# A change to a kernel

A Trainium2 kernel in raw Bass. Each change is traced through the code before it is run; then its result is given, and at the end why.

## The inputs

From the reference program:

~~~python
D_MODEL = 1024
BATCH = 1
SEQ = 1024
DEPTH = 1
DEC_BATCH = 8
DEC_SEQ = 1
PAST_LEN = 1024
PAGE_SIZE = 128
HEAD_DIM = 64
H_FOX = 6
H_SB = 6
FOX_W = H_FOX * HEAD_DIM
SB_W = H_SB * HEAD_DIM
D_LRU = D_MODEL - FOX_W - SB_W
LRU_BLOCKS = 4
LRU_BW = D_LRU // LRU_BLOCKS
LRU_C = 8.0
LRU_CONV = 4
D_FF = 2816
FFN_CONV = 3
Q_BLOCK = 128
DN_ALPHA = (2 * DEPTH) ** 0.25
DN_BETA = (8 * DEPTH) ** -0.25
LN_EPS = 1e-5
FGATE_BIAS = 3.0
IN_SIZES = (FOX_W, FOX_W, FOX_W, H_FOX, SB_W, SB_W, SB_W, D_LRU, D_LRU)
IN_SCALES = (1.0, 1.0, DN_BETA, 1.0, 1.0, 1.0, DN_BETA, 1.0, 1.0)
IN_SPLITS = tuple(int(v) for v in np.cumsum(IN_SIZES)[:-1])
kernel_name = "hybrid_fox_sb_rglru_step"
~~~

The reference program's inputs, by name, type and shape:

~~~text
x_prompt: float32 [1, 1024, 1024]
x_sample: float32 [8, 1, 1024]
cache_fox_k: float32 [1, 80, 128, 6, 64]
cache_fox_v: float32 [1, 80, 128, 6, 64]
cache_fox_logf: float32 [1, 80, 128, 6]
cache_sb_k: float32 [1, 80, 128, 6, 64]
cache_sb_v: float32 [1, 80, 128, 6, 64]
state_lru_h: float32 [1, 8, 256]
state_lru_conv: float32 [1, 8, 3, 256]
state_ffn_conv: float32 [1, 8, 2, 2816]
page_table: int32 [8, 8]
c_prompt: float32 [1, 1024]
c_sample: float32 [8, 1024]
w_ada: float32 [1, 1024, 6144]
b_ada: float32 [1, 6144]
w_in: float32 [1, 1024, 2822]
b_fgate: float32 [1, 6]
w_lru_conv: float32 [1, 4, 256]
b_lru_conv: float32 [1, 256]
w_rgate: float32 [1, 4, 64, 64]
b_rgate: float32 [1, 256]
w_igate: float32 [1, 4, 64, 64]
b_igate: float32 [1, 256]
lru_lambda: float32 [1, 256]
w_out: float32 [1, 1024, 1024]
ln1_g: float32 [1, 1024]
ln1_b: float32 [1, 1024]
w_up: float32 [1, 1024, 5632]
w_ffn_conv: float32 [1, 3, 2816]
b_ffn_conv: float32 [1, 2816]
w_down: float32 [1, 2816, 1024]
ln2_g: float32 [1, 1024]
ln2_b: float32 [1, 1024]
~~~

## The kernel

This version passes the check below. Parts that the changes do not touch are left out, as marked.

~~~python
import concourse.bass as bass
from concourse import mybir
from concourse.alu_op_type import AluOpType as ALU
from contextlib import ExitStack
F32 = mybir.dt.float32
F32R = mybir.dt.float32r
I32 = mybir.dt.int32
BF16 = mybir.dt.bfloat16
ACT = mybir.ActivationFunctionType
AX = mybir.AxisListType
ds = bass.ds
P = 128
def hybrid_step(nc, i, o):
    SEQ, D = i["x_prompt"].shape[1:]
    NB = i["x_sample"].shape[0]
    TOK = SEQ + NB
    NCH = 3
    CH = TOK // NCH
    KT = D // P
# ... lines 20 to 27 left out
    FT = DFF // P
# ... lines 29 to 38 left out
    with ExitStack() as ctx:
# ... lines 40 to 55 left out
        acts_raw = stR.enter_context(nc.sbuf_tensor("acts_raw", [P, KT, TOK], F32))
# ... lines 57 to 64 left out
        w_raw = sb("w_raw", [P, 4, KT, P])
# ... lines 66 to 195 left out
        HT = 2 * QC
        HK = KT // 2
# ... lines 198 to 203 left out
        u_a = sb9("u_a", [P, TOK])
        u_c = sb9("u_c", [P, TOK])
        u_p = sb9("u_p", [P, HT])
        u_b = sb9("u_b", [P, HT])
# ... lines 208 to 211 left out
        t_raw = st9.enter_context(nc.sbuf_tensor("t_raw", [P, 3, HK, HT], F32))
        g_raw = st9.enter_context(nc.sbuf_tensor("g_raw", [P, 2, 2, TOK], F32))
        st9.close()
        t4_raw = acts_raw[:, 0:HK, HT:TOK]
# ... lines 216 to 305 left out
        t_s = sem("t_s")
# ... lines 307 to 312 left out
        s_sum = sem("s_sum")
        w_c = sem("w_c")
        w_s = sem("w_s")
        u_pm = sem("u_pm")
        d_pm = sem("d_pm")
        d_ev = sem("d_ev")
        a_sn = sem("a_sn")
        v_c = sem("v_c")
        v_g = sem("v_g")
        u_d = sem("u_d")
        u_k = sem("u_k")
        u_g_ = sem("u_g_")
        u_h = sem("u_h")
        u_l = sem("u_l")
        y_b = sem("y_b")
        y_t = sem("y_t")
# ... lines 329 to 416 left out
        at = PRE
# ... lines 418 to 436 left out
        order = [("k", 0)]
# ... lines 438 to 453 left out
        AFTER = {16: "bias", 18: "kf", 19: "peak", 21: "level", 24: "own", 26: "vf", SB_Z + 2: "tail",
                 LATE + 8: "ks", LATE + 11: "vs", X1_AT + 9: "lru"}
# ... lines 456 to 468 left out
        at = PRE
# ... lines 470 to 513 left out
        PRE_Y = 3
# ... lines 515 to 519 left out
        def q4(ap):
            return ap.rearrange("p (j n) -> p j n", n=QC)
        def chunk_cols(j):
            return slice(j * QC, j * QC + QP)
        def tile_cols(tt):
            at = tt * P // QP * QC + tt * P % QP
            return slice(at, at + P)
# ... lines 527 to 538 left out
            return KT // 2 * (n // KT) + n % (KT // 2), n // (KT // 2) % 2
        A0_BANK = {3: 0, 0: 1, 2: 2, 1: 3}
        B0_BANK = {0: 4, 3: 5, 2: 6, 1: 7}
        P0_AT = {(0, 3): 1, (0, 0): 2, (0, 2): 3, (1, 0): 4, (1, 3): 5, (1, 2): 6}
        def acc(role, p):
# ... lines 544 to 553 stand in the diff
            for name in products(p) if p < FT else ("D0", "D1", "D2", "D3"):
                Q[p, name] = len(Q)
                if name[0] == "D":
                    n_d += 1
                    DONE[p, name] = 4 * n_d
                else:
                    n_u += 1
                    DONE[p, name] = 4 + n_u
        BY_Q = list(Q)
        def x_at(p, name):
            return BY_Q[Q[p, name] + 4] if Q[p, name] + 4 < len(BY_Q) else None
        def raw_of(p, name):
            at = 2 * (p % 2)
            if name[0] == "D" and p < FT:
                return w_raw[:, at + int(name[1]) % 2, 0:HK]
            if name[0] == "D":
                k, h = int(name[1]) // 2, int(name[1]) % 2
                return w_gated[:, k, 512 * h:512 * h + 512].rearrange("p (k n) -> p k n", n=P)
            return {"A11": w_raw[:, at, 0:HK], "A12": w_raw[:, at, HK:KT], "S4": w_raw[:, at, HK:KT], "A21": w_raw[:, at + 1, 0:HK],
                    "S2": s_blocks[:, 1], "S1": s_blocks[:, 0],
                    "S3": w_raw[:, at + 1, 0:HK], "A22": w_raw[:, at + 1, HK:KT]}[name]
# ... lines 575 to 581 stand in the diff
                n = int(name[1]) - 1
                return t_hi[:, n], t_lo[:, n]
            k, t = {"A11": (first, 0), "A12": (second, 0), "S4": (second, HT), "A22": (first, HT)}[name]
            return acts_hi[:, k, t:t + HT], acts_lo[:, k, t:t + HT]
        block = ctx.enter_context(nc.Block())
# ... lines 587 to 604 left out
        def _(sp):
# ... lines 606 to 618 left out
            sp.dma_start(x_rows[:, :, 0:D // 2], xv[:, :, 0:D // 2]).then_inc(s_x[0], 16)
# ... lines 620 to 622 left out
            for h in range(2):
                t = slice(h * TT // 2, (h + 1) * TT // 2)
                sp.dma_start(x_rows[:, t, D // 2:D], xv[:, t, D // 2:D]).then_inc(s_x[1 + h], 16)
# ... lines 626 to 650 left out
            def ring_free(n):
                if n < NRING:
                    sp.wait_ge(s_ko, 1)
                elif n - NRING < NKEYS:
# ... lines 655 to 701 left out
            def mix_load(t0, t1, half, done):
                cols = slice(SEQ // 2 * half, SEQ // 2 * half + SEQ // 2)
# ... lines 704 to 723 left out
                    sp.wait_ge(n_r, 6 * (n - 2) + 6)
                sp.dma_start(x_tile[:, n % 2], x_rows_d[:, tt]).then_inc(n_x[n % 2], 16)
            def pair_load(p):
                if p == 1:
                    sp.wait_ge(n_r, 6 * len(ORDER))
# ... lines 729 to 735 stand in the diff
            def down_load(p):
# ... lines 737 to 745 stand in the diff
            pair_load(2)
            for p in range(2, FT, 2):
                pair_load(p + 1)
                down_load(p)
                if p + 2 < FT:
                    pair_load(p + 2)
            sp.wait_ge(w_s, Q[FT - 2, "A22"] + 1)
            for k in range(2):
                sp.dma_start(w_last[:, k], w_down[:, FT - 2 + k]).then_inc(y_wl, 16)
            sp.wait_ge(u_pm, DONE[FT - 1, "S3"])
            sp.dma_start(ln2g[:], i["ln2_g"].to_broadcast([P, D])).then_inc(y_b, 16)
            sp.dma_start(ln2b[:], i["ln2_b"].to_broadcast([P, D])).then_inc(y_b, 16)
# ... lines 758 to 768 left out
            for c in range(2):
                half = slice(512 * c, 512 * c + 512)
# ... lines 771 to 782 left out
        def _(pool):
# ... lines 784 to 807 left out
            nc.gpsimd.memset(f_rk[:].bitcast(F32), 1.0).then_inc(s_fz, 1)
            G = nc.gpsimd
            for n in range(LASTC * KT):
                cols = chunk_cols(CHUNK[n // KT])
# ... lines 812 to 823 stand in the diff
                G.tensor_tensor(s_blocks[:, 1], s_blocks[:, 0], a11, ALU.subtract).then_inc(s_sum, 1)
                G.tensor_tensor(a21, a11, a21, ALU.subtract).then_inc(s_sum, 1)
                pool.wait_ge(s_sum, s0 + 3)
                pool.wait_ge(w_s, Q[p, "A12"] + 1)
                G.tensor_tensor(a12, a12, s_blocks[:, 1], ALU.subtract).then_inc(s_sum, 1)
# ... lines 829 to 834 left out
        def _(dve):
# ... lines 836 to 846 left out
            nc.vector.tensor_reduce(sel[:], ident[:].rearrange("p (j c) -> p c j", c=32)[:, 0:NC], AX.X, ALU.add)
# ... lines 848 to 859 left out
            def split(n):
# ... lines 861 to 867 left out
                V.tensor_tensor(w_lo[:, slot, :, 0:cols], w_raw[:, slot, :, 0:cols], w_hi[:, slot, :, 0:cols].bitcast(F32),
                                ALU.subtract).then_inc(s_wlo, 1)
            def mod_pair(fh):
# ... lines 871 to 875 left out
                k = slice(KT + KT // 2 * fh, KT + KT // 2 * (fh + 1))
                nc.vector.tensor_scalar(modT[:, k], modT[:, k], 1.0, None, ALU.add).then_inc(s_one, 1)
            for fh in range(2):
                mod_pair(fh)
                for n in range(KT * fh, KT * fh + KT):
# ... lines 881 to 887 left out
                    nc.vector.tensor_tensor(acts_lo[:, f, h * 512:h * 512 + 512], h_full[:, n % 2],
                                            acts_hi[:, f, h * 512:h * 512 + 512].bitcast(F32), ALU.subtract).then_inc(s_hlo, 1)
# ... lines 890 to 897 left out
            nc.vector.tensor_tensor(acts_lo[:, :, SEQ:TOK], hs_full[:], acts_hi[:, :, SEQ:TOK].bitcast(F32), ALU.subtract).then_inc(s_hs, 1)
# ... lines 899 to 902 left out
            def reduce(r):
# ... lines 904 to 910 left out
                V.tensor_reduce(scores[:, kind, NPG // 2 * half:NPG // 2 * half + NPG // 2, b],
                                pages.rearrange("p a (h d) -> p a h d", d=HD), AX.X, ALU.add).then_inc(s_kd, 1)
# ... lines 913 to 920 left out
            def gates_sum():
# ... lines 922 to 931 left out
                step(V.tensor_tensor(fparts[:, 1].bitcast(F32R), fcum, fparts[:, 0], ALU.subtract))
# ... lines 933 to 1010 left out
            def set_up():
# ... lines 1012 to 1019 left out
                V.tensor_reduce(d_grp[:], ident[0:R48, 0:R48].rearrange("p (b h) -> p b h", h=H), AX.X, ALU.add)
                V.tensor_reduce(d_head[:], ident[:].rearrange("p (g c) -> p c g", c=32)[:, 0:H], AX.X, ALU.add)
# ... lines 1022 to 1030 left out
            def decode_step(g):
# ... lines 1032 to 1038 left out
                if g == 17:
# ... lines 1040 to 1043 left out
                    dstep(V.tensor_reduce(sums[:, 0], z_fox.rearrange("p k n -> p n k"), AX.X, ALU.max))
# ... lines 1045 to 1052 left out
                if g == 20:
                    dve.wait_ge(s_pm, JOB["peak"] + 1)
                    V.tensor_copy(d_small[:, 1:2], ps_dense[0:R48, P:P + 1])
                    emptied("peak", V.tensor_reduce(d_small[:, 0:1], ps_dense[0:R48, 0:P + 1], AX.X, ALU.max, negate=True))
# ... lines 1057 to 1087 left out
            def take_set(name):
# ... lines 1089 to 1095 left out
                acc, new = d_acc[:, kind, 0:cols], ps_dense[:, 0:cols]
                if n % NPG == 0:
                    emptied(name, V.tensor_copy(acc, new))
                else:
                    emptied(name, V.tensor_tensor(acc, acc, new, ALU.add))
# ... lines 1101 to 1110 left out
            def conv_step(t, ks):
                xr, xc = XR_BUF[t], XC_BUF[t]
                if ks[0] == 0:
# ... lines 1114 to 1116 left out
                for k in ks:
# ... lines 1118 to 1123 left out
                if ks[-1] == 2:
                    V.tensor_copy(lru_cols[:, t, 0:3], xr[:, SEQ - 3:SEQ])
                    rstep(V.tensor_copy(lru_cols[:, t, 4 + NB:4 + 2 * NB], xr[:, SEQ:TOK]))
                    RV["conv", t] = rd
            def lru_step(g):
# ... lines 1129 to 1159 left out
                for t in range(LT):
# ... lines 1161 to 1164 left out
                    if g == NU + 2:
                        rstep(V.tensor_copy(acts_hi[:, 2 * WT + t], x))
                        rstep(V.tensor_tensor(acts_lo[:, 2 * WT + t], x, acts_hi[:, 2 * WT + t].bitcast(F32), ALU.subtract))
            def mix_low(n):
                t, qb, c = UNITS[HALVES[n]]
                half = slice(qb // 4 * 512, qb // 4 * 512 + 512)
# ... lines 1171 to 1174 left out
                V.tensor_tensor(acts_lo[:, t, half] if last else mix_lo[:], mix_lo[:].bitcast(F32), hi, ALU.subtract).then_inc(v_l, 1)
            def split_into(m, slot, round_, hi, lo, nk=KT):
# ... lines 1177 to 1179 left out
                V.tensor_tensor(lo, w_raw[:, slot, 0:nk], hi.bitcast(F32), ALU.subtract).then_inc(g_ws, 1)
# ... lines 1181 to 1184 left out
            for g in range(NU + V_LAG):
# ... lines 1186 to 1205 left out
                if g == NU - 5:
# ... lines 1207 to 1211 left out
                    V.tensor_tensor(acts_lo[:, 0:2 * WT, SEQ:TOK], d_out[:], acts_hi[:, 0:2 * WT, SEQ:TOK].bitcast(F32), ALU.subtract).then_inc(o_l, 1)
# ... lines 1213 to 1223 left out
            k1 = slice(4 * KT, 5 * KT)
# ... lines 1225 to 1242 left out
            def h2_hi(c, fs=range(KT)):
                cols = chunk_cols(CHUNK[c])
                for f in fs:
# ... lines 1246 to 1248 left out
                    if c == LASTC:
                        dve.wait_ge(n_hi, n + 1)
                        V.tensor_tensor(acts_lo[:, f, cols], h2_full[:, n % 2, 0:QP], acts_hi[:, f, cols].bitcast(F32), ALU.subtract).then_inc(n_lo2, 1)
# ... lines 1252 to 1254 left out
            def norm_tile(n, tt):
# ... lines 1256 to 1274 left out
                V.tensor_scalar(dst, x, st[:, 12:13], st[:, 15:16], ALU.subtract, ALU.mult).then_inc(n_r, 1)
# ... lines 1276 to 1289 left out
            def sample_acts(js):
                cols = slice(QS * js.start, QS * js.stop)
# ... lines 1292 to 1297 left out
                V.tensor_tensor(lo, src, hi.bitcast(F32), ALU.subtract).then_inc(n_sa, 1)
            tv = 0
            def mix(out, in0, in1, op):
                nonlocal tv
                tv += 1
                V.tensor_tensor(out, in0, in1, op).then_inc(t_v, 1)
                dve.wait_ge(t_v, tv)
            b11, b21, b12, b22 = [(acts_hi[:, k, t:t + HT].bitcast(F32), acts_lo[:, k, t:t + HT].bitcast(F32))
                                  for t in (0, HT) for k in (slice(0, HK), slice(HK, KT))]
            t1, t2, t3 = [t_raw[:, n] for n in range(3)]
# ... lines 1308 to 1323 left out
            sample_acts(slice(1, NJ))
            h2_hi(2, range(2, 6))
            dve.wait_ge(o_pm, NJ * KT)
            sample_acts(slice(0, 1))
# ... lines 1328 to 1334 left out
            def sub(p, name):
                at = Q[p, name] % 4
                dve.wait_ge(w_c, Q[p, name] + 1)
                V.tensor_tensor(wq_lo[:, at], raw_of(p, name), wq_hi[:, at].bitcast(F32), ALU.subtract).then_inc(w_s, 1)
            def ahead(p, name):
                if x_at(p, name):
                    sub(*x_at(p, name))
            def t_sub(n, t):
                dve.wait_ge(t_c, n)
                V.tensor_tensor(t_lo[:, t], t_raw[:, t], t_hi[:, t].bitcast(F32), ALU.subtract).then_inc(t_s, 1)
# ... lines 1345 to 1352 stand in the diff
                    dve.wait_ge(u_l, p)
                ua, uc = q4(u_a[:]), q4(u_c[:])
                V.tensor_scalar(u_c[:], u_a[:], wc(2, p), vecT[:, A_BFC + p:A_BFC + p + 1], ALU.mult, ALU.add).then_inc(u_d, 1)
                dve.wait_ge(u_d, 3 * p + 1)
                for n in (1, 0):
                    d = 2 - n
                    V.scalar_tensor_tensor(out=uc[:, :, d:QP], in0=ua[:, :, 0:QP - d], scalar=wc(n, p), in1=uc[:, :, d:QP], op0=ALU.mult, op1=ALU.add)
                    V.scalar_tensor_tensor(out=uc[:, 1:NJ, 0:d], in0=ua[:, 0:NJ - 1, QP - d:QP], scalar=wc(n, p), in1=uc[:, 1:NJ, 0:d], op0=ALU.mult, op1=ALU.add)
                    V.scalar_tensor_tensor(out=uc[:, :, QP:QC], in0=sfc[:, :, :, n, p], scalar=wc(n, p), in1=uc[:, :, QP:QC],
                                           op0=ALU.mult, op1=ALU.add).then_inc(u_d, 1)
                    if n == 1:
                        dve.wait_ge(u_d, 3 * p + 2)
            def gate(p):
                uc = q4(u_c[:])
                dve.wait_ge(u_g_, p + 1)
                if p == 0:
# ... lines 1369 to 1378 stand in the diff
                if p >= FT - 2:
                    V.tensor_copy(g_smp[:, p % 2].rearrange("p (j n) -> p j n", n=QS), uc[:, :, QP:QC]).then_inc(y_gs, 1)
                V.tensor_copy(g_buf[:, p % 2, 0], u_c[:]).then_inc(u_h, 1)
                dve.wait_ge(u_h, p + 1)
                V.tensor_tensor(g_buf[:, p % 2, 1], u_c[:], g_buf[:, p % 2, 0].bitcast(F32), ALU.subtract).then_inc(u_l, 1)
            def first_half(p):
                dve.wait_ge(u_pm, DONE[p, "A12"])
                dve.wait_ge(a_sn, 3 * (p - 1) + 1)
                dve.wait_ge(u_k, p)
                dve.wait_ge(u_d, 3 * p)
                V.tensor_tensor(q4(u_a[:])[:, 0:2], q4(u_p[:]), acc("a", p), ALU.add).then_inc(v_c, 1)
            def second_half(p, name, role):
                dve.wait_ge(u_pm, DONE[p, name])
                dve.wait_ge(a_sn, 3 * (p - 1) + 2)
                if role == "d":
                    dve.wait_ge(v_c, VC(p, 2))
                V.tensor_tensor(q4(u_a[:])[:, 2:4], q4(u_a[:])[:, 2:4], acc(role, p), ALU.add).then_inc(v_c, 1)
            def other_half(p):
                dve.wait_ge(a_sn, 3 * (p - 1) + 3)
                V.tensor_tensor(q4(u_b[:]), q4(u_b[:]), acc("c", p), ALU.add).then_inc(v_c, 1)
            def gate_weights():
                dve.wait_ge(y_gr, 1)
                dve.wait_ge(y_wl, 32)
                for k in range(2):
                    V.tensor_tensor(w_gated[:, k], w_last[:, k], y2_bank(2).rearrange("p a n -> p (a n)"), ALU.mult).then_inc(y_w, 1)
            def down_add(p, j):
# ... lines 1405 to 1411 stand in the diff
                        V.tensor_tensor(smp[:, 2 * h:2 * h + 2], smp[:, 2 * h:2 * h + 2], bank[:, :, QP:QC], ALU.add).then_inc(d_ev, 1)
            dve.wait_ge(n_lo, LASTC * KT)
            dve.wait_ge(n_lo2, KT)
            mix(t1, *b12, ALU.add)
            sub(1, "A11")
            mix(t2, *b22, ALU.add)
            sub(1, "A12")
            mix(t3, t2, t1, ALU.subtract)
            mix(t1, t1, b11[0], ALU.subtract)
            sub(1, "A21")
            conv(0)
            mix(t1, t1, b11[1], ALU.subtract)
            sub(1, "A22")
# ... lines 1425 to 1449 stand in the diff
                    gate_weights()
                ahead(p, "S1")
                if p == FT - 1:
                    second_half(p, "S4", "d")
                    ahead(p, "S4")
                    conv(p)
                    other_half(p)
                    ahead(p, "S3")
                else:
                    other_half(p)
                    ahead(p, "S3")
                    if p % 2 == 0:
# ... lines 1462 to 1468 stand in the diff
                    ahead(p, "S4")
                    conv(p)
                ahead(p, "A22")
            gate(FT - 1)
            def samples_last():
                dve.wait_ge(y_a, 1)
                V.tensor_tensor(smp_acc[:], smp_acc[:], y2_bank(PRE_Y)[:, 0, 0:KT * NB].rearrange("p (k b) -> p k b", b=NB), ALU.add).then_inc(y_a, 1)
# ... lines 1476 to 1479 left out
            def norm2(n):
                rows = P if YORDER[n] < TT else NB
                bank, y, st = y2_flat(n)[0:rows], y_tile[n % NY][0:rows], ln_st[0:rows, n % 2]
                for c in range(2):
                    dve.wait_ge(y_t, n + 1 + (c if n >= LAST_Y else 0))
# ... lines 1485 to 1494 left out
                V.scalar_tensor_tensor(out=y, in0=bank, scalar=st[:, 12:13], in1=ln2g[0:rows], op0=ALU.subtract, op1=ALU.mult).then_inc(y_g, 1)
# ... lines 1496 to 1499 left out
                if n >= LAST_Y:
                    dve.wait_ge(y_d, 4 * n + 4)
                    dve.wait_ge(y_g, n + 1)
                    for c in range(2):
                        half = slice(512 * c, 512 * c + 512)
                        V.scalar_tensor_tensor(out=y[:, half], in0=y[:, half], scalar=st[:, 15:16], in1=ln2b[:, half], op0=ALU.mult, op1=ALU.add).then_inc(y_z, 1)
            for n in range(len(YORDER)):
                if n == PRE_Y:
# ... lines 1508 to 1510 left out
        def _(act):
# ... lines 1512 to 1536 left out
            def mod_rows(n, slot, bank, reused=True):
# ... lines 1538 to 1540 left out
                nc.scalar.activation(ada_rows[:, slot], bank, ACT.Copy).then_inc(s_arow, 1)
# ... lines 1542 to 1557 left out
            smps = {"kf": o["s_fox_k"], "vf": o["s_fox_v"], "ks": o["s_sb_k"], "vs": o["s_sb_v"]}
            def evict(u):
# ... lines 1560 to 1564 left out
                if c == 0:
                    if (kind, x) == ("v", 0):
                        act.wait_ge(s_atr, ADA_N)
                    elif kind == "v":
                        act.wait_ge(t_m, 2 * TURN["v", x - 1] + 2)
                    elif kind == "k" and x >= 2:
                        act.wait_ge(f_s, UP * (x - 1))
                    elif kind == "q" and x >= WT:
                        act.wait_ge(s_fp, 2)
                        act.wait_ge(s_lo_, 32)
                    elif kind == "x" and x % 2 == 1:
                        act.wait_ge(r_d, RV["scan", 0])
                if kind == "f":
                    last = A.activation(lgT[:, a:a + CH], bank[0:H, 0:CH], ACT.Copy)
                elif kind == "x":
                    last = A.activation((XR_BUF, XG_BUF)[x % 2][x // 2][:, a:a + CH], bank[:, 0:CH], ACT.Copy)
                else:
                    if c == NCH - 1:
                        A.activation(smpT[:, smp_at(kind, x)], bank[:, b - a:CH], ACT.Copy)
                    if kind == "q":
                        last = A.activation(qT[:, x, a:b], bank[:, 0:b - a], ACT.Identity, scale=SCALE)
                    else:
                        last = A.activation((kT[:, x % 2] if kind == "k" else vT)[:, a:b], bank[:, 0:b - a], ACT.Copy)
                last.then_inc(s_pe, 1)
            def query_rows(kind, bank, done, count):
                if kind:
                    act.wait_ge(s_sq, 16)
                A.activation(smp_rows[0:NB, 0:W], bank[0:NB, 0:W], ACT.Copy).then_inc(done, 1)
                act.wait_ge(done, count)
                act.dma_start(sq_scr[:, kind * W:kind * W + W], smp_rows[0:NB, 0:W]).then_inc(s_sq, 16)
            ROWS = ("kf", "vf", "ks", "vs")
            def rows_out(name):
# ... lines 1597 to 1601 left out
                A.activation(smp_rows[0:NB, 0:W], ps_dense[0:NB, 0:W], ACT.Copy).then_inc(s_pe, 1)
                act.wait_ge(s_pe, JOB[name] + 1)
                act.dma_start(smps[name][0].rearrange("b t h d -> (b t) (h d)"), smp_rows[0:NB, 0:W]).then_inc(s_rows, 16)
            def lru_out():
                act.wait_ge(s_pm, JOB["lru"] + 1)
                act.wait_ge(s_rows, 16 * 4)
                A.activation(lru_rows, psA[0:RWS, 1, 0:DL], ACT.Copy).then_inc(s_pe, 1)
# ... lines 1609 to 1613 left out
            def gate(name):
                g, t, c = "ri".index(name[0]), int(name[1]), int(name[2])
                act.wait_ge(s_pm, JOB[name] + 1)
                if (g, t, c) == (0, 1, 0):
                    act.wait_ge(t_m, 2 * TURN["v", NP2 - 1] + 2)
                at = (A_BR, A_BI)[g] + t
                A.activation((RG_BUF, IG_BUF)[g][t][:, c * CH:c * CH + CH], ps_dense[:, 0:CH], ACT.Sigmoid,
                             bias=vecT[:, at:at + 1]).then_inc(s_pe, 1)
            def before_dense(g):
                if BEFORE.get(g, "f")[0] in "ri":
                    gate(BEFORE[g])
            def after_values(g):
# ... lines 1626 to 1628 left out
                elif name == "lru":
                    lru_out()
                elif name and name[0] in "ri":
                    gate(name)
# ... lines 1633 to 1665 left out
            def to_tokens(kind, x):
# ... lines 1667 to 1678 left out
                for half in range(2):
                    if half:
                        act.wait_ge(t_m, n + 2)
                    A.activation(tok[:, slot, half * TT // 2:(half + 1) * TT // 2].rearrange("p t n -> p (t n)"), psT[:, half], ACT.Copy).then_inc(t_e, 1)
# ... lines 1683 to 1685 left out
            def take_turned(u):
# ... lines 1687 to 1689 left out
                for hd in range(2):
                    act.wait_ge(t_m, 2 * TURN["u", u] + hd + 1)
                    A.activation(pt[:, u % 2, hd, 0:n], psT[:, hd, 0:n], ACT.Copy).then_inc(t_e, 1)
# ... lines 1693 to 1699 left out
            def odds(u):
# ... lines 1701 to 1709 left out
                elif x == 0:
# ... lines 1711 to 1713 left out
            def take_values(u):
                t, qb, c = UNITS[u]
                act.wait_ge(v_m, u + 1)
                half = slice(qb // 4 * 512, qb // 4 * 512 + 512)
                hi = qT[:, t, half].bitcast(F32R) if u != HALVES[-1] else acts_hi[:, t, half]
                A.activation(hi, ps_val, ACT.Copy).then_inc(v_h, 1)
# ... lines 1720 to 1722 left out
                A.activation(mix_lo[:].bitcast(F32), ps_val, ACT.Copy).then_inc(v_e, 1)
# ... lines 1724 to 1727 left out
            def w_cast(n):
                act.wait_ge(s_wl[n % 2], 16 * (n // 2 + 1))
                act.wait_ge(s_pm, JOB[NCH * (n - 1) - 1] + 1)
                A.activation(w_hi[:, n % 2], w_raw[:, n % 2], ACT.Copy).then_inc(s_whi, 1)
# ... lines 1732 to 1782 left out
            def gate_evict(c, m):
                act.wait_ge(o_pm, c * KT + m + 1)
                if c == SAMPLED:
                    A.activation(smp_r[:, m], out_bank(c, m)[:, QP:QP + NB], ACT.Copy)
# ... lines 1787 to 1822 left out
            def first_out(half, j):
# ... lines 1824 to 1826 left out
                else:
                    act.wait_ge(u_pm, 2 * half + 2)
                A.activation((u_a[:], ub0)[half][:, j * QC:(j + 1) * QC], bank, ACT.Copy).then_inc(p0_c, 1)
            for f in range(KT):
                h2_evict(LASTC, f)
            def freed(p, name):
                n = Q[p, name]
                if n < 4:
                    act.wait_ge(u_pm, n + 1)
                    return
                old = BY_Q[n - 4]
                act.wait_ge(d_pm if old[1][0] == "D" else u_pm, DONE[old])
            def cast(p, name):
# ... lines 1840 to 1842 left out
                elif name[0] == "S":
                    act.wait_ge(s_sum, VC(p, int(name[1])))
                elif p == FT:
# ... lines 1846 to 1848 left out
                A.activation(wq_hi[:, Q[p, name] % 4], raw_of(p, name), ACT.Copy).then_inc(w_c, 1)
            def ahead(p, name):
                if x_at(p, name):
                    cast(*x_at(p, name))
            def t_cast(t):
                act.wait_ge(t_v, (5, 6, 3)[t])
# ... lines 1855 to 1861 stand in the diff
                    act.wait_ge(u_k, p)
                if n == 2:
                    act.wait_ge(v_g, p)
                act.wait_ge(u_pm, done)
                A.activation((q4(u_p[:]), q4(u_a[:])[:, 2:4], q4(u_b[:]))[n], acc("X", p), ACT.Copy).then_inc(a_sn, 1)
# ... lines 1867 to 1886 stand in the diff
            cast(1, "A11")
            first_out(0, 1)
            cast(1, "A12")
            cast(1, "A21")
            first_out(1, 1)
            cast(1, "A22")
            t_cast(2)
            gelu(0)
# ... lines 1895 to 1913 stand in the diff
                ahead(p, "S1")
                if p == FT - 1:
                    ahead(p, "S4")
                snap(p, 2)
                ahead(p, "S3")
                if p % 2 == 0:
                    for j in range(4):
                        ahead(p, "D%d" % j)
                if p < FT - 1:
                    ahead(p, "S4")
                ahead(p, "A22")
            gelu(FT - 1)
            act.wait_ge(y_f, 1)
            A.activation(ffn_rows[:], y2_bank(2)[0:NRF, 0, 0:2 * P].rearrange("r (c p) -> r c p", p=P), ACT.Copy).then_inc(y_f, 1)
# ... lines 1928 to 1937 left out
        def _(pe):
# ... lines 1939 to 1943 left out
            def ada(w, dst):
                for k in range(KT):
                    g = slice(k % 4 * 32, k % 4 * 32 + 32)
# ... lines 1947 to 2002 left out
            def dense(u, ks=range(KT), ready=None):
# ... lines 2004 to 2008 left out
                elif u >= 2:
                    pe.wait_ge(s_pe, u - 1)
                bank = dense_bank(u)
                for k in ks:
# ... lines 2013 to 2017 left out
                if ks[-1] == KT - 1:
# ... lines 2019 to 2049 left out
            def scores_of(u):
# ... lines 2051 to 2058 left out
                elif u >= 2:
                    pe.wait_ge(b_z, u - HALF_U - 1)
                rows, keys = slice(qb * P, qb * P + P), slice(512 * c, 512 * c + n)
                bank = score_bank(u)
                diag = ends(u)
                for hd in range(2):
                    r = slice(HD * hd, HD * hd + HD)
                    last = nc.tensor.matmul(bank[:, hd, 0:n], qT[r, t, rows], kT[r, t % 2, keys], start=True, stop=not fox and not diag)
                if fox:
                    for hd in range(2):
                        r = slice(64 * hd + 32 * (t % 2), 64 * hd + 32 * (t % 2) + 4)
# ... lines 2070 to 2087 left out
            def values(u):
# ... lines 2089 to 2097 left out
                for b in range(width(u) // P):
                    kb = 4 * c + b
                    for hd in range(2):
                        r = slice(HD * hd, HD * hd + HD)
# ... lines 2102 to 2121 left out
            def aux(name):
# ... lines 2123 to 2128 left out
                elif name == "peak":
# ... lines 2130 to 2133 left out
                elif name == "level":
                    pe.wait_ge(d_d, DV["level"])
                    last = nc.tensor.matmul(ps_dense[:, 0:R48], ones_w[0:R48], d_diag[:], start=True, stop=True)
                elif name == "own":
                    pe.wait_ge(d_d, DV["own"])
                    last = nc.tensor.matmul(ps_dense[0:NB, 0:R48], d_grp[:], d_diag[:], start=True, stop=True)
                elif name in ("kf", "vf", "ks", "vs"):
                    at = (2 if name[0] == "k" else 4) + (name[1] == "s")
                    last = query_rows(at, ps_dense)
                elif name == "lru":
# ... lines 2144 to 2147 left out
                elif name[0:2] in ("fv", "sv"):
                    last = values_products("fs".index(name[0]), int(name[2:]))
                elif name[0:2] in ("fo", "so"):
# ... lines 2151 to 2154 left out
                else:
                    g, t, c = "ri".index(name[0]), int(name[1]), int(name[2])
                    pe.wait_ge(r_d, RV["conv", t])
# ... lines 2158 to 2192 left out
            def out_mms(c, m, ks):
                a, b = SPANS[c]
                for k in ks:
# ... lines 2196 to 2200 left out
            def out_early(g):
# ... lines 2202 to 2205 left out
                elif g == NU:
# ... lines 2207 to 2235 left out
            def to_rows(dst, tt):
                cols = tile_cols(tt) if tt < TT else slice(0, NB)
# ... lines 2238 to 2288 left out
            def first_up(half, j, ks=range(KT)):
                bank = ps[:, (A0_BANK, B0_BANK)[half][j], 0:QC]
                for k in ks:
# ... lines 2292 to 2313 left out
            for j in (0, 3, 2):
                for ks in (range(0, 3), range(3, 6), range(6, KT)):
# ... lines 2316 to 2318 left out
                    last = first_up(1, j, ks)
# ... lines 2320 to 2322 left out
            for half in range(2):
                first_up(half, 1, range(0, HK)).then_inc(u_pm, 1)
                first_up(half, 1, range(HK, KT)).then_inc(u_pm, 1)
            def product(p, name, role, opens_):
                at, (hi, lo), bank = Q[p, name] % 4, acts_of(name), acc(role, p)
                pe.wait_ge(w_s, Q[p, name] + 1)
                for k in range(HK):
                    for w, a in ((wq_hi, hi), (wq_hi, lo), (wq_lo, hi)):
                        for c in range(2):
                            last = nc.tensor.matmul(bank[:, c], w[:, at, k], a[:, k, c * QC:(c + 1) * QC],
                                                    start=opens_ and k == 0 and w is wq_hi and a is hi, stop=k == HK - 1 and w is wq_lo,
                                                    skip_group_check=not opens_)
                last.then_inc(u_pm, 1)
            def down_block(p, j):
                at = Q[p, "D%d" % j] % 4
                hi, lo = [w[:, at].rearrange("p k n -> p (k n)").rearrange("p (k n) -> p k n", k=2) for w in (wq_hi, wq_lo)]
                pe.wait_ge(w_s, Q[p, "D%d" % j] + 1)
                for m in (2 * j, 2 * j + 1):
                    cols = slice(m % 2 * P, m % 2 * P + P)
                    for h in range(2):
# ... lines 2343 to 2353 stand in the diff
                                    at_ = (2 * h + c) * QC
# ... lines 2355 to 2378 stand in the diff
                    nc.tensor.matmul(bank[:, f // 4, f % 4 * P:f % 4 * P + P], resT[:, f, cols], ident[:],
                                     start=f % 4 == 0, stop=f % 4 == 3, is_transpose=True, skip_group_check=True)
            def gate_rows():
                pe.wait_ge(v_c, VC(FT - 1, 1))
                for m in range(KT):
# ... lines 2384 to 2418 stand in the diff
                    for j in range(4):
                        down_block(p, j)
# ... lines 2421 to 2426 stand in the diff
                    tile_rows(0)
                pe.wait_ge(a_sn, 3 * (p - 1) + 3)
                pe.wait_ge(t_s, 4)
                product(p, "A22", "X", False)
# ... lines 2431 to 2436 stand in the diff
                return last
            pe.wait_ge(u_l, FT - 1)
            pe.wait_ge(w_s, Q[FT, "D1"] + 1)
            tile_down(0, 0)
            pe.wait_ge(u_k, FT)
            pe.wait_ge(y_w, 2)
            for c in range(2):
                last = nc.tensor.transpose(y2_bank(2)[0:NRF, 0, c * P:c * P + P], ffn_cols[:, 5 * c:5 * c + 5].rearrange("p r f -> p (r f)"), ident[:])
            last.then_inc(y_f, 1)
# ... lines 2446 to 2458 stand in the diff
                    last = nc.tensor.matmul(y2_bank(PRE_Y)[:, 0, m * NB:(m + 1) * NB], w_last[:, k, m * P:m * P + P], g_smp[:, k],
                                            start=k == 0, stop=k == 1)
            last.then_inc(y_a, 1)
            for at in range(PRE_Y + 1, len(YSEQ)):
                if at == PRE_Y + 4:
# ... lines 2464 to 2466 left out
                if YSEQ[at] == TT:
                    pe.wait_ge(y_a, 4)
                    to_rows(y2_bank(at), TT).then_inc(y_t, 1)
                    continue
                tile_rows(at)
                tile_down(at, 0)
                if at < len(YSEQ) - 1:
                    tile_down(at, 1).then_inc(y_t, 1)
                else:
                    for h in range(2):
                        tile_down(at, 1, range(h, h + 1)).then_inc(y_t, 1)
# ... lines 2478 to 2505 left out
~~~

## The check

Each version is built for the chip and then run in the instruction-level simulator with its race detector on. The run must end, and the outputs must be finite and agree with the reference within bounds. A version can fail by a data race, a semaphore race, a deadlock, NaN or inf, wrong values, a read of memory that it has not written, or a refusal by the build. The simulator fills memory that was never written with NaN and refuses most reads of bytes that still belong to an earlier tile. The race detector takes semaphore waits and drains, with what follows from them, as order. Queue order serves between TensorE's matmuls and transposes, except in the row-tile case below; on another engine it does not order a compute instruction's write after an earlier compute instruction's read, whatever the distance. It also counts as data races, when nothing orders them, two engines on one PSUM bank and 32-partition quadrant, reads included; two matmuls from different row tiles of one tiling mode into one bank and quadrant; and two Pool instructions in which different Q7 cores both read or both write the same 16 partitions, the cores being counted from each operand's start partition. A wait on an engine's compute instruction covers its earlier compute instructions. Most reads of SBUF or PSUM bytes last written under another tensor's name are refused, padding included.

## Change 1, to the kernel above

~~~diff
--- before.py
+++ after.py
@@ -544,10 +544,13 @@
             k = ("X", "a", "c", "d").index(role) + p - 1
             return ps[:, k % 4 * 2:k % 4 * 2 + 2, 0:QC]
         def products(p):
-            if p == 1:
-                return ("A11", "A12", "A21", "A22")
+            if p < PLAIN:
+                return ("A11", "A12", "A21", "A22", *(("D0", "D1", "D2", "D3") if p % 2 == 0 else ()))
             tail = ("S4", "S3") if p == FT - 1 else ("S3", *(("D0", "D1", "D2", "D3") if p % 2 == 0 else ()), "S4")
             return ("A11", "A12", "S2", "S1", *tail, "A22")
+        PLAIN = 3
+        WHOLE = {1: ("ac", "Xd"), 2: ("Xa", "dc")}
+        D_ROLES = {p: "aX" if p < PLAIN else "da" for p in range(2, FT, 2)}
         Q, DONE = {}, {}
         n_u = n_d = 0
         for p in range(1, FT + 1):
@@ -575,7 +578,7 @@
         def d_loads(p, j):
             return 16 * (2 * (p // 2 - 1) + j // 2 + 1)
         def VC(p, n):
-            return 4 * (p - 2) + n
+            return 4 * (p - PLAIN) + n
         def acts_of(name):
             first, second = slice(0, HK), slice(HK, KT)
             if name in ("S1", "S2", "S3"):
@@ -729,7 +732,7 @@
                 elif p == 2:
                     sp.wait_ge(g_ws, KT + 4)
                 else:
-                    sp.wait_ge(w_s, Q[p - 2, "A22"] + 1)
+                    sp.wait_ge(w_s, Q[p - 2, products(p - 2)[-1]] + 1)
                 for j in range(2):
                     at = j * DFF + p * P
                     sp.dma_start(w_raw[:, 2 * (p % 2) + j], w_up[:, :, at:at + P]).then_inc(u_wl[p % 2], 16)
@@ -737,9 +740,10 @@
                 for j in range(4):
                     if j == 0:
                         sp.wait_ge(w_s, Q[p, "A11"] + 1)
-                        sp.wait_ge(s_sum, VC(p, 3))
+                        if p >= PLAIN:
+                            sp.wait_ge(s_sum, VC(p, 3))
                     else:
-                        sp.wait_ge(w_s, Q[p, ("S3", "D0", "D1")[j - 1]] + 1)
+                        sp.wait_ge(w_s, Q[p, ("S3" if p >= PLAIN else "A21", "D0", "D1")[j - 1]] + 1)
                     src = w_down[:, p - 2:p, 2 * P * j:2 * P * j + 2 * P]
                     sp.dma_start(raw_of(p, "D%d" % j).rearrange("p (a k) n -> p a (k n)", a=2), src).then_inc(d_wl[j % 2], 16)
             pair_load(1)
@@ -812,12 +816,12 @@
                 pool.wait_ge(n_hi, n + 1)
                 G.tensor_tensor(acts_lo[:, n % KT, cols], h2_full[:, n % 2, 0:QP], acts_hi[:, n % KT, cols].bitcast(F32), ALU.subtract).then_inc(n_lo, 1)
             pool.wait_ge(n_lo2, KT)
-            for p in range(2, FT):
+            for p in range(PLAIN, FT):
                 at, s0 = 2 * (p % 2), VC(p, 0)
                 a11, a12 = w_raw[:, at, 0:HK], w_raw[:, at, HK:KT]
                 a21, a22 = w_raw[:, at + 1, 0:HK], w_raw[:, at + 1, HK:KT]
                 pool.wait_ge(u_wl[p % 2], 32 * ((p + 1) // 2))
-                if p >= 3:
+                if p > PLAIN:
                     pool.wait_ge(w_s, Q[p - 1, "S1"] + 1)
                 G.tensor_tensor(s_blocks[:, 0], a21, a22, ALU.add).then_inc(s_sum, 1)
                 pool.wait_ge(s_sum, s0 + 1)
@@ -1345,8 +1349,8 @@
             def conv(p):
                 if p == 0:
                     dve.wait_ge(p0_c, 2 * NJ - 1)
-                elif p == 1:
-                    dve.wait_ge(a_sn, 2)
+                elif p < PLAIN:
+                    dve.wait_ge(a_sn, 3 * p - 1)
                 else:
                     dve.wait_ge(v_c, VC(p, 3 if p == FT - 1 else 4))
                 if p:
@@ -1369,10 +1373,10 @@
                     dve.wait_ge(p0_c, 2 * NJ)
                     V.tensor_tensor(u_c[:], u_c[:], ub0, ALU.mult).then_inc(v_g, 1)
                 else:
-                    dve.wait_ge(v_c, VC(p, 4)) if p > 1 else dve.wait_ge(a_sn, 3)
+                    dve.wait_ge(v_c, VC(p, 4)) if p >= PLAIN else dve.wait_ge(a_sn, 3 * p)
                     dve.wait_ge(u_pm, DONE[p, "A22"])
                     V.tensor_tensor(uc[:, 2:4], uc[:, 2:4], q4(u_b[:]), ALU.mult)
-                    V.tensor_tensor(uc[:, 0:2], uc[:, 0:2], acc("X", p), ALU.mult).then_inc(v_g, 1)
+                    V.tensor_tensor(uc[:, 0:2], uc[:, 0:2], acc(WHOLE[p][1][0] if p < PLAIN else "X", p), ALU.mult).then_inc(v_g, 1)
                 dve.wait_ge(v_g, p + 1)
                 if p >= 2:
                     dve.wait_ge(d_pm, 16 * (p // 2))
@@ -1405,7 +1409,7 @@
                 for m in (2 * j, 2 * j + 1):
                     res, smp = q4(resT[:, m]), smp_acc[:, m].rearrange("p (j n) -> p j n", n=QS)
                     for h in range(2):
-                        bank = acc("da"[h], p)
+                        bank = acc(D_ROLES[p][h], p)
                         dve.wait_ge(d_pm, 16 * (p // 2 - 1) + 2 * m + h + 1)
                         V.scalar_tensor_tensor(out=res[:, 2 * h:2 * h + 2, 0:QP], in0=bank[:, :, 0:QP], scalar=modT[:, 5 * KT + m, 0:1],
                                                in1=res[:, 2 * h:2 * h + 2, 0:QP], op0=ALU.mult, op1=ALU.add)
@@ -1425,25 +1429,30 @@
             mix(t2, t2, t1, ALU.subtract)
             gate(0)
             ahead(1, "A11")
-            dve.wait_ge(u_pm, DONE[1, "A21"])
-            mix(t4_raw, b21[0], t2, ALU.subtract)
-            t_sub(3, 1)
             ahead(1, "A12")
+            conv(1)
             ahead(1, "A21")
             ahead(1, "A22")
-            t_sub(3, 0)
-            conv(1)
-            t_sub(3, 2)
-            for p in range(2, FT):
+            t_sub(2, 0)
+            gate(1)
+            ahead(2, "A11")
+            t_sub(2, 2)
+            ahead(2, "A12")
+            conv(2)
+            dve.wait_ge(u_pm, DONE[2, "A21"])
+            mix(t4_raw, b21[0], t2, ALU.subtract)
+            ahead(2, "A21")
+            t_sub(3, 1)
+            ahead(2, "A22")
+            for j in range(4):
+                down_add(2, j)
+                ahead(2, "D%d" % j)
+            mix(t4_raw, t4_raw, b21[1], ALU.add)
+            for p in range(PLAIN, FT):
                 ahead(p, "A11")
-                if p == 2:
-                    gate(1)
                 first_half(p)
                 ahead(p, "A12")
-                if p > 2:
-                    gate(p - 1)
-                if p == 2:
-                    mix(t4_raw, t4_raw, b21[1], ALU.add)
+                gate(p - 1)
                 ahead(p, "S2")
                 second_half(p, "S1", "c")
                 if p == FT - 1:
@@ -1462,7 +1471,7 @@
                         for j in range(4):
                             down_add(p, j)
                             ahead(p, "D%d" % j)
-                    if p == 2:
+                    if p == PLAIN:
                         dve.wait_ge(t_c, 4)
                         V.tensor_tensor(acts_lo[:, 0:HK, HT:TOK], t4_raw, acts_hi[:, 0:HK, HT:TOK].bitcast(F32), ALU.subtract).then_inc(t_s, 1)
                     second_half(p, "S4", "d")
@@ -1855,7 +1864,7 @@
                 A.activation(t_hi[:, t], t_raw[:, t], ACT.Copy).then_inc(t_c, 1)
             def snap(p, n):
                 done = DONE[p, ("A11", "S2", "S3")[n]]
-                if n == 0 and p >= 3:
+                if n == 0 and p > PLAIN:
                     act.wait_ge(v_c, VC(p - 1, 1))
                 if n == 1:
                     act.wait_ge(u_d, 3 * p)
@@ -1867,20 +1876,23 @@
             def gelu(p):
                 if p == 0:
                     act.wait_ge(p0_c, 2 * NJ - 1)
-                elif p == 1:
-                    act.wait_ge(a_sn, 2)
+                elif p < PLAIN:
+                    act.wait_ge(a_sn, 3 * p - 1)
                 else:
                     act.wait_ge(v_c, VC(p, 3 if p == FT - 1 else 4))
                 A.activation(ffn_cols[:, 0:2, p], u_a[:, TOK - 2 - QS:TOK - QS], ACT.Copy)
                 A.activation(ffn_cols[:, 2:2 + NB, p].rearrange("p (j n) -> p j n", n=QS), q4(u_a[:])[:, :, QP:QC], ACT.Copy).then_inc(u_k, 1)
                 act.wait_ge(u_d, 3 * p + 3)
                 A.activation(u_c[:], u_c[:], ACT.Gelu_apprx_tanh).then_inc(u_g_, 1)
-            def whole(n):
-                act.wait_ge(u_pm, DONE[1, ("A12", "A12", "A22")[n]])
+            def whole(p, n):
+                role = (WHOLE[p][0] + WHOLE[p][1][1])[n]
+                act.wait_ge(u_pm, DONE[p, ("A12", "A12", "A22")[n]])
                 if n < 2:
-                    act.wait_ge(u_d, 3)
-                    act.wait_ge(u_k, 1)
-                A.activation((q4(u_a[:])[:, 0:2], q4(u_a[:])[:, 2:4], q4(u_b[:]))[n], acc("acd"[n], 1), ACT.Copy).then_inc(a_sn, 1)
+                    act.wait_ge(u_d, 3 * p)
+                    act.wait_ge(u_k, p)
+                elif p > 1:
+                    act.wait_ge(v_g, p)
+                A.activation((q4(u_a[:])[:, 0:2], q4(u_a[:])[:, 2:4], q4(u_b[:]))[n], acc(role, p), ACT.Copy).then_inc(a_sn, 1)
             for half, js in ((0, (3, 0, 2)), (1, (0, 3, 2))):
                 for j in js:
                     first_out(half, j)
@@ -1895,19 +1907,29 @@
             ahead(1, "A11")
             t_cast(0)
             t_cast(1)
-            whole(0)
-            whole(1)
+            whole(1, 0)
+            whole(1, 1)
             ahead(1, "A12")
             ahead(1, "A21")
-            whole(2)
+            whole(1, 2)
             ahead(1, "A22")
-            for p in range(2, FT):
+            gelu(1)
+            ahead(2, "A11")
+            whole(2, 0)
+            whole(2, 1)
+            ahead(2, "A12")
+            ahead(2, "A21")
+            whole(2, 2)
+            ahead(2, "A22")
+            for j in range(4):
+                ahead(2, "D%d" % j)
+            for p in range(PLAIN, FT):
                 snap(p, 0)
                 ahead(p, "A11")
                 gelu(p - 1)
                 ahead(p, "A12")
                 snap(p, 1)
-                if p == 2:
+                if p == PLAIN:
                     act.wait_ge(t_v, 8)
                     A.activation(acts_hi[:, 0:HK, HT:TOK], t4_raw, ACT.Copy).then_inc(t_c, 1)
                 ahead(p, "S2")
@@ -2343,11 +2365,13 @@
                         unit = 16 * (p // 2 - 1) + 2 * m + h
                         if m:
                             pe.wait_ge(d_ev, unit - 1)
+                        elif p < PLAIN:
+                            pe.wait_ge(a_sn, 3 * p - 1)
                         elif h == 0:
                             pe.wait_ge(v_g, p)
                         else:
                             pe.wait_ge(v_c, VC(p, 1))
-                        bank = acc("da"[h], p)
+                        bank = acc(D_ROLES[p][h], p)
                         for k in range(2):
                             for w, n in ((hi, 0), (hi, 1), (lo, 0)):
                                 for c in range(2):
@@ -2355,24 +2379,35 @@
                                     last = nc.tensor.matmul(bank[:, c], w[:, k, cols], g_buf[:, k, n, at_:at_ + QC],
                                                             start=k == 0 and w is hi and n == 0, stop=k == 1 and w is lo)
                         last.then_inc(d_pm, 1)
-            def whole(name, roles):
-                at, ks = Q[1, name] % 4, slice(0, HK) if name[2] == "1" else slice(HK, KT)
-                pe.wait_ge(w_s, Q[1, name] + 1)
+            def whole(p, name):
+                at, ks = Q[p, name] % 4, slice(0, HK) if name[2] == "1" else slice(HK, KT)
+                roles = WHOLE[p][name[1] == "2"]
+                pe.wait_ge(w_s, Q[p, name] + 1)
                 for k in range(HK):
                     for w, a in ((wq_hi, acts_hi), (wq_hi, acts_lo), (wq_lo, acts_hi)):
                         for h in range(2):
-                            bank = acc(roles[h], 1)
+                            bank = acc(roles[h], p)
                             for c in range(2):
                                 last = nc.tensor.matmul(bank[:, c], w[:, at, k], a[:, ks.start + k, (2 * h + c) * QC:(2 * h + c + 1) * QC],
                                                         start=name[2] == "1" and k == 0 and w is wq_hi and a is acts_hi,
                                                         stop=name[2] == "2" and k == HK - 1 and w is wq_lo)
                 last.then_inc(u_pm, 1)
             pe.wait_ge(p0_c, 2 * NJ - 1)
-            whole("A11", "ac")
-            whole("A12", "ac")
+            whole(1, "A11")
+            whole(1, "A12")
             pe.wait_ge(p0_c, 2 * NJ)
-            whole("A21", "Xd")
-            whole("A22", "Xd")
+            whole(1, "A21")
+            whole(1, "A22")
+            pe.wait_ge(a_sn, 2)
+            whole(2, "A11")
+            whole(2, "A12")
+            pe.wait_ge(a_sn, 3)
+            pe.wait_ge(v_g, 2)
+            whole(2, "A21")
+            whole(2, "A22")
+            pe.wait_ge(u_l, 2)
+            for j in range(4):
+                down_block(2, j)
             def tile_rows(at):
                 bank, cols = y2_bank(at), tile_cols(YSEQ[at])
                 for f in range(KT):
@@ -2384,35 +2419,33 @@
                     last = nc.tensor.transpose(y2_bank(2)[:, m // 4, m % 4 * P:m % 4 * P + P],
                                                modT[:, 5 * KT + m, 0:1].to_broadcast([P, P]), ident[:])
                 last.then_inc(y_gr, 1)
-            for p in range(2, FT):
-                if p == 2:
-                    pe.wait_ge(a_sn, 1)
+            for p in range(PLAIN, FT):
+                if p == PLAIN:
+                    pe.wait_ge(d_ev, 15)
                 else:
                     pe.wait_ge(v_c, VC(p - 1, 1))
                     if p % 2 == 1:
                         pe.wait_ge(d_ev, 16 * (p // 2))
                 product(p, "A11", "X", True)
-                if p == 2:
-                    pe.wait_ge(a_sn, 2)
+                if p == PLAIN:
+                    pe.wait_ge(a_sn, 3 * (p - 1))
                 else:
                     pe.wait_ge(v_c, VC(p - 1, 3))
                 product(p, "A12", "a", True)
                 pe.wait_ge(a_sn, 3 * (p - 1) + 1)
-                pe.wait_ge(t_s, 1)
+                pe.wait_ge(t_s, 3)
                 product(p, "S2", "X", False)
                 if p == FT - 1:
                     gate_rows()
-                if p == 2:
-                    pe.wait_ge(a_sn, 3)
+                if p == PLAIN:
+                    pe.wait_ge(v_g, p)
                 else:
                     pe.wait_ge(v_c, VC(p - 1, 4))
-                pe.wait_ge(t_s, 2)
                 product(p, "S1", "c", True)
                 if p == FT - 1:
                     pe.wait_ge(v_g, p)
                     product(p, "S4", "d", True)
                 pe.wait_ge(a_sn, 3 * (p - 1) + 2)
-                pe.wait_ge(t_s, 3)
                 product(p, "S3", "X", False)
                 if p % 2 == 0:
                     pe.wait_ge(u_l, p)
@@ -2421,6 +2454,8 @@
                     pe.wait_ge(d_ev, 8 * p - 1)
                 if p < FT - 1:
                     pe.wait_ge(v_g, p)
+                    if p == PLAIN:
+                        pe.wait_ge(d_ev, 16)
                     product(p, "S4", "d", True)
                 if p == FT - 1:
                     pe.wait_ge(v_c, VC(FT - 1, 3))
@@ -2431,6 +2466,8 @@
             def tile_down(at, k, hs=range(2)):
                 bank, cols = y2_bank(at), tile_cols(YSEQ[at])
                 for w, x in ((wq_hi, 0), (wq_lo, 0), (wq_hi, 1)):
+                    if (at, k, x) == (0, 1, 1):
+                        pe.wait_ge(u_l, FT)
                     for h in hs:
                         last = nc.tensor.matmul(bank[:, h], g_buf[:, k, x, cols], w[:, Q[FT, "D%d" % (2 * k + h)] % 4].rearrange("p k n -> p (k n)"),
                                                 start=False, stop=k == 1 and x == 1, skip_group_check=True)
@@ -2446,13 +2483,14 @@
             pe.wait_ge(v_c, VC(FT - 1, 4))
             tile_rows(1)
             tile_down(1, 0)
+            pe.wait_ge(w_s, Q[FT, "D3"] + 1)
+            pe.wait_ge(u_h, FT)
+            tile_down(0, 1).then_inc(y_t, 1)
+            tile_down(1, 1).then_inc(y_t, 1)
             pe.wait_ge(y_f, 2)
             tile_rows(2)
             tile_down(2, 0)
-            pe.wait_ge(u_l, FT)
-            pe.wait_ge(w_s, Q[FT, "D3"] + 1)
-            for at in range(PRE_Y):
-                tile_down(at, 1).then_inc(y_t, 1)
+            tile_down(2, 1).then_inc(y_t, 1)
             pe.wait_ge(y_gs, 2)
             for m in range(KT):
                 for k in range(2):
~~~

### Trace

1. Hunks in order.
- `products`, `PLAIN=3`, `WHOLE`, `D_ROLES`: p=2 becomes four plain products plus D0..D3. This renumbers Q and DONE.
- `VC`: base moves from 2 to 3 (v_c, s_sum).
- SP: `pair_load` and `down_load` waits on w_s and s_sum.
- Pool: loop starts at 3.
- DVE `conv`, `gate`, `down_add`: waits a_sn, and banks through `WHOLE` and `D_ROLES`. The sequence for p=1, 2 is rewritten.
- ACT `snap`, `gelu`, `whole(p, n)` and its sequence.
- PE `down_block`, `whole(p, name)`, prologue for 2, loop waits from 3, and the final `tile_down` order with u_h and u_l.

2. Numbering, with FT=22. p=1 has Q 0..3, DONE 5..8. p=2 has Q 4..7, DONE 9..12, and D0..D3 Q 8..11 with d_pm 4, 8, 12, 16. p=3 has A11 12, A12 13, S2 14, S1 15, S3 16, S4 17, A22 18, with DONE 13..19. `first_up` leaves u_pm at 4, and PE issues whole(1), whole(2), then the loop, so u_pm counts agree.

3. Do ACT and DVE cast and subtract in Q order? `ahead` shifts by 4: (1,A11..A22) give Q 4..7, (2,A11..A22) give D0..D3, (2,D0..D3) give Q 12..15, and p=3's A11, A12, S2, S1, S3, S4, A22 go on. Both engines list that same order, so w_c and w_s thresholds name the right items.

4. Banks from `k % 4 * 2`. p=1: X 0-1, a 2-3, c 4-5, d 6-7. p=2: X 2-3, a 4-5, c 6-7, d 0-1. p=3: X 4-5, a 6-7, c 0-1, d 2-3.
- whole(2,A11/A12) write X, a = 2-5, last read by ACT whole(1,0), (1,1); `a_sn, 2` covers them.
- whole(2,A21/A22) write d = 0-1, read by DVE gate(1) (`v_g, 2`), and c = 6-7, read by whole(1,2) (`a_sn, 3`).
- The readers for p=2 are ACT "Xa" then "c", and gate with 'd'. Roles and halves match `WHOLE`.

5. Down blocks of p=2: "aX" gives banks 4-5 and 2-3. Could they start before eviction? At m=0 both h wait `a_sn, 3 * p - 1` = 5, which is whole(2,1). Unit 2 waits d_ev 1 and unit 3 waits d_ev 2, each the previous use of its bank. `u_l, 2` covers g_buf 0 and 1.

6. PE at p=3.
- A11 writes 4-5 after d_ev 15, which is unit 14, the last in a. Unit 15 sits in 2-3.
- A12 writes 6-7 after a_sn 6 (whole(2,2)).
- S2 follows a_sn 7, snap(3,0).
- S1 writes 0-1 after v_g 3, gate(2).
- S4 writes 2-3 after the added `d_ev, 16`.

At p=4, A11 on 6-7 waits v_c VC(3,1)=1, A12 on 0-1 waits 3, and S1 on 2-3 waits 4. Its down blocks use d = 4-5 after v_g 4 and a = 0-1 after VC(4,1). Odd p=5 waits d_ev 32. These rotate correctly to the end.

7. ACT buffers. whole(2,0/1) overwrite u_a: `u_d, 6` closes conv(1)'s reads and `u_k, 2` closes gelu(1)'s. whole(2,2) overwrites u_b after v_g 2, gate(1)'s read. snap(3,1) waits u_d 9 and u_k 3, snap(3,2) waits v_g 3. First use of u_p is snap(3,0), with nothing to protect.

8. DVE buffers. conv(1) waits a_sn 2 and u_l 1; conv(2) waits a_sn 5 and u_l 2, so u_c is free after gate(1)'s split. first_half(3) waits u_k 3 and u_d 9. gate(2) overwrites g_buf[0] only after `d_pm` 16.

9. Raw weights. D0 at w_raw slot 0 waits w_s 5 (A11); D1 at slot 1 waits w_s 7 (A21); D2 waits 9, D3 waits 10. pair_load(4) waits Q[2,"D3"]+1 = 12, which covers A12, A22, D2 and D3. pair_load(3) waits 4. Skipping s_sum at p=2 is consistent, since Pool no longer touches those slots. Pool p=3 waits u_wl[1] 64, both pairs 1 and 3; its four sums give s_sum 1..4, matching VC(3,n). Its a12 overwrite waits w_s 14. Pool p=4 waits w_s 16, S1 of p=3.

10. The t blocks. ACT casts t 2, 0, 1 as t_c 1, 2, 3. DVE's t_sub(2,0), (2,2), (3,1) wait 2, 2, 3, all enough. PE needs t_s 3 before S2, then 4 before A22. Does t4_raw overwrite live activations? Its declaration against acts_lo is left out, but the later in-place form suggests aliasing. The last plain read of k 0:HK, t≥HT is A21 of p=2, and `dve.wait_ge(u_pm, DONE[2, "A21"])` = 11 covers it. A12 and A22 of p=2 read HK:KT. From p=3, A11 reads only t<HT. ACT's cast waits t_v 8: six mixes plus two, so it is met. The fourth t_s comes at p=3 outside the even-only branch.

11. Deadlock. ACT after gelu(1) casts D0 on u_pm 9; PE reaches it with a_sn 2 and w_s 5. DVE gate(1) needs u_g_ 2, already issued. PE A21 needs v_g 2, then u_pm 11 frees D2's cast and DVE's mix. Cast D3 needs u_pm 12. down_block 0 then alternates with down_add(2,0), after which d_pm 4 frees the (3,A11) cast. (3,S2) needs s_sum 2, from Pool, which needs only pair 3. At p=3, gelu(2) needs conv(2), long past; gate(2) needs d_pm 16, given before PE enters the loop. No cycle appears.

12. The tail. PE now runs tile_down(0,1) after w_s D3 and `u_h, FT`. The first two passes read only g_buf[:,1,0], whose last copy is u_h 22. Before x=1, `pe.wait_ge(u_l, FT)` stands, and tile_down(1,1), (2,1) follow it. gate(21) needs gelu(21), which precedes ACT's y_f wait, so u_h arrives. y_t still rises in order 0, 1, 2. Bank of at=2 is still rewritten only after y_f 2. The samples' matmul in y2_bank(PRE_Y) remains behind u_l 22, so gate's PSUM read is finished.

13. The group flags: start in `whole` falls on name[2]=="1", k 0, hi/hi, for each bank; the D blocks open anew per unit. The Trainium skill's PSUM page says `first_mm` clears the whole bank over the written quadrants; each bank holds one open group, so no partial sum is lost.

14. No fault was found. The riskiest new access is p=3's reuse of banks 4-5 and 2-3 behind p=2's down blocks, closed by `pe.wait_ge(d_ev, 15)` and `pe.wait_ge(d_ev, 16)`. Next is t4_raw, closed by the DONE[2,"A21"] wait. Residual risk lies in omitted lines such as the waits in `cast`. The forecast is a pass.

Verdict before the run: it passes the check (chance of passing: 88 in 100).

### Result

The version passed the check.

## Why change 1 passed

A near version failed with a data race:

~~~text
RaceCondition: Single-core race (core 0)
WRITE(w_raw) without proper synchronization with prior op WRITE(w_raw) that updates d_wl0 to 32, but this WRITE only waited on d_wl0 >= 16. Both are SDMA packets (numbered per (queue, engine) ring, over the whole run, in the order their producers registered them): prior is packets on HWDGE queue of SP (qSPDynamicHW) engines 0,1,2,3,4,5,6,7,8,9,10,11,12,13,14,15 (#354 on engine 0); current is packets on HWDGE queue of SP (qSPDynamicHW) engines 0,1,2,3,4,5,6,7,8,9,10,11,12,13,14,15 (#356 on engine 0): same ring (engine 0), but no packet from #354 up to (not including) #356 carries DMB or WB, and [cut]
[cut]
~~~

From that version to this one:

~~~diff
--- before.py
+++ after.py
@@ -733,5 +733,5 @@
                     sp.wait_ge(g_ws, KT + 4)
                 else:
-                    sp.wait_ge(w_s, Q[p - 2, "A22"] + 1)
+                    sp.wait_ge(w_s, Q[p - 2, products(p - 2)[-1]] + 1)
                 for j in range(2):
                     at = j * DFF + p * P
@@ -2467,4 +2467,6 @@
                 bank, cols = y2_bank(at), tile_cols(YSEQ[at])
                 for w, x in ((wq_hi, 0), (wq_lo, 0), (wq_hi, 1)):
+                    if (at, k, x) == (0, 1, 1):
+                        pe.wait_ge(u_l, FT)
                     for h in hs:
                         last = nc.tensor.matmul(bank[:, h], g_buf[:, k, x, cols], w[:, Q[FT, "D%d" % (2 * k + h)] % 4].rearrange("p k n -> p (k n)"),
@@ -2482,11 +2484,12 @@
             tile_rows(1)
             tile_down(1, 0)
+            pe.wait_ge(w_s, Q[FT, "D3"] + 1)
+            pe.wait_ge(u_h, FT)
+            tile_down(0, 1).then_inc(y_t, 1)
+            tile_down(1, 1).then_inc(y_t, 1)
             pe.wait_ge(y_f, 2)
             tile_rows(2)
             tile_down(2, 0)
-            pe.wait_ge(u_l, FT)
-            pe.wait_ge(w_s, Q[FT, "D3"] + 1)
-            for at in range(PRE_Y):
-                tile_down(at, 1).then_inc(y_t, 1)
+            tile_down(2, 1).then_inc(y_t, 1)
             pe.wait_ge(y_gs, 2)
             for m in range(KT):
~~~

The easiest place to break was the reuse of `w_raw`. `raw_of` puts D0 and D2 of p=2 in `w_raw[:, 0, 0:HK]` and D1 and D3 in slot 1. `pair_load(4)` refills slots 0 and 1. In the plain list for p=2, A22 has Q 7 and D0 to D3 have Q 8 to 11. Before the change, and for every p from 3, A22 follows the D blocks, so `Q[p - 2, "A22"] + 1` covered them.

The near version kept that wait, which now means w_s 8. SP had also waited for w_s 9 before D2's load and w_s 10 before D3's. Nothing made it wait for D2 or D3. The message fits: the prior write takes d_wl0 to 32, which is D2's load, while the new write was ordered only behind 16, D0's load. The current write is likely `pair_load(4)` into slot 0.

`Q[p - 2, products(p - 2)[-1]] + 1` gives w_s 12, the subtraction of D3, which follows all four blocks. The rule comes from the message and from the Trainium skill's DMA page: the same queue or ring does not order two DMAs' writes to the same bytes; the completion wait does.

On a chip. No chip run of this version is shown, and a pass in the simulator leaves that open.

The trace in hindsight. The forecast was right. Step 9 decided it: it recounts `pair_load(4)` as waiting for 12 and says that this covers D2 and D3, the very blocks that the near version left open. Recounted from the code, the Q and DONE values, the bank rotation, the d_ev and a_sn thresholds and the six plus two t_v increments hold. 

Step 10 rested on an unseen declaration for whether `t4_raw` aliases live activations; its wait for u_pm 11 holds either way. Step 14 leaves the waits inside `cast` open. The pass settles both doubts for the simulator only. Step 14 ranked PSUM reuse as riskiest, while the near run broke at the weight buffer.

To carry over. When a change reorders the uses of a shared load buffer, recompute which use is now last and check that the next DMA into the buffer waits for that one. A wait that names the formerly last block still builds, yet leaves later loads into the same slots unordered.
